# First feed-forward block: Pool's last gate-times-value product written with fixed counts after the loop

A Trainium2 kernel in raw Bass, reviewed for correctness before it was run.

## The reference

~~~python
import math
import jax, jax.numpy as jnp
from jax import lax
import numpy as np
D_MODEL = 1024
BATCH = 1
SEQ = 256
DEPTH = 1
CHUNK = 64
D_RNN = 1280
H_RNN = 16
RNN_BLOCK = D_RNN // H_RNN
CONV_A = 4
LRU_C = 8.0
H_ATT = 16
HEAD_DIM = 64
D_ATT = H_ATT * HEAD_DIM
Q_BLOCK = 128
D_FF = 3 * D_MODEL
CONV_F = 3
N_BRANCH = 2
D_IN = 2 * D_RNN + 3 * D_ATT + H_ATT + N_BRANCH * D_MODEL
RMS_EPS = 1e-6
def rms_norm(x, gain):
    xf = x.astype(jnp.float32)
    y = xf * lax.rsqrt(jnp.mean(xf * xf, axis=-1, keepdims=True) + RMS_EPS)
    return (y * gain.astype(jnp.float32)).astype(x.dtype)
def causal_dwconv(x, w, b):
    k_w, c = w.shape
    y = lax.conv_general_dilated(
        x, w[:, None, :].astype(x.dtype), window_strides=(1,), padding=[(k_w - 1, 0)],
        dimension_numbers=("NWC", "WIO", "NWC"), feature_group_count=c)
    return y + b.astype(x.dtype)
def rg_lru(xc, w_a, b_a, w_x, b_x, lam):
    bsz, s, _ = xc.shape
    xb = xc.reshape(bsz, s, H_RNN, RNN_BLOCK)
    r = jax.nn.sigmoid(jnp.einsum("bshi,hij->bshj", xb, w_a).reshape(bsz, s, D_RNN) + b_a)
    i = jax.nn.sigmoid(jnp.einsum("bshi,hij->bshj", xb, w_x).reshape(bsz, s, D_RNN) + b_x)
    log_a = -LRU_C * r.astype(jnp.float32) * jax.nn.softplus(-lam.astype(jnp.float32))
    a = jnp.exp(log_a)
    b_term = jnp.sqrt(-jnp.expm1(2.0 * log_a)) * (i * xc).astype(jnp.float32)
    def combine(left, right):
        a1, h1 = left
        a2, h2 = right
        return a1 * a2, a2 * h1 + h2
    _, h = lax.associative_scan(combine, (a, b_term), axis=1)
    return h.astype(xc.dtype)
def forgetting_attention(q, k, v, f_logit):
    bsz, s, _ = q.shape
    q = q.reshape(bsz, s, H_ATT, HEAD_DIM).transpose(0, 2, 1, 3)
    k = k.reshape(bsz, s, H_ATT, HEAD_DIM).transpose(0, 2, 1, 3)
    v = v.reshape(bsz, s, H_ATT, HEAD_DIM).transpose(0, 2, 1, 3)
    cum = jnp.cumsum(jax.nn.log_sigmoid(f_logit.astype(jnp.float32)), axis=1).transpose(0, 2, 1)
    scale = 1.0 / math.sqrt(HEAD_DIM)
    outs = []
    for blk in range(s // Q_BLOCK):
        qs, qe = blk * Q_BLOCK, (blk + 1) * Q_BLOCK
        sc = jnp.einsum("bhqd,bhkd->bhqk", q[:, :, qs:qe], k[:, :, :qe]).astype(jnp.float32) * scale
        sc = sc + cum[:, :, qs:qe, None] - cum[:, :, None, :qe]
        allowed = jnp.arange(qe)[None, :] <= jnp.arange(qs, qe)[:, None]
        sc = jnp.where(allowed, sc, -jnp.inf)
        p = jax.nn.softmax(sc, axis=-1).astype(v.dtype)
        outs.append(jnp.einsum("bhqk,bhkd->bhqd", p, v[:, :, :qe]))
    o = jnp.concatenate(outs, axis=2)
    return o.transpose(0, 2, 1, 3).reshape(bsz, s, D_ATT)
def first_inputs(seed: int = 0) -> dict:
    key = jax.random.key(seed)
    ks = jax.random.split(key, 24)
    f32 = jnp.float32
    nrm = lambda k, shape, fan_in: jax.random.normal(k, shape, f32) * (fan_in ** -0.5)
    gain = lambda k: 1.0 + 0.05 * jax.random.normal(k, (DEPTH, D_MODEL), f32)
    small = lambda k, shape: 0.01 * jax.random.normal(k, shape, f32)
    u = jax.random.uniform(ks[9], (DEPTH, D_RNN), f32, 0.9, 0.999)
    a0 = u ** (1.0 / LRU_C)
    lru_lambda = jnp.log(a0) - jnp.log1p(-a0)
    return {
        "x": jax.random.normal(ks[0], (BATCH, SEQ, D_MODEL), f32),
        "mix_norm_pre": gain(ks[1]),
        "mix_norm_post": gain(ks[2]),
        "w_in": nrm(ks[3], (DEPTH, D_MODEL, D_IN), D_MODEL),
        "conv_a_w": nrm(ks[4], (DEPTH, CONV_A, D_RNN), CONV_A),
        "conv_a_b": small(ks[5], (DEPTH, D_RNN)),
        "w_rg_a": nrm(ks[6], (DEPTH, H_RNN, RNN_BLOCK, RNN_BLOCK), RNN_BLOCK),
        "b_rg_a": small(ks[7], (DEPTH, D_RNN)),
        "w_rg_x": nrm(ks[8], (DEPTH, H_RNN, RNN_BLOCK, RNN_BLOCK), RNN_BLOCK),
        "b_rg_x": small(ks[10], (DEPTH, D_RNN)),
        "lru_lambda": lru_lambda,
        "b_forget": jax.random.uniform(ks[11], (DEPTH, H_ATT), f32, 1.0, 4.0),
        "b_merge": small(ks[12], (DEPTH, N_BRANCH, D_MODEL)),
        "w_proj_a": nrm(ks[13], (DEPTH, D_RNN, D_MODEL), D_RNN),
        "w_proj_b": nrm(ks[14], (DEPTH, D_ATT, D_MODEL), D_ATT),
        "w_out": nrm(ks[15], (DEPTH, D_MODEL, D_MODEL), D_MODEL),
        "ffn_norm_pre": gain(ks[16]),
        "ffn_norm_post": gain(ks[17]),
        "w_up": nrm(ks[18], (DEPTH, D_MODEL, 2 * D_FF), D_MODEL),
        "conv_f_w": nrm(ks[19], (DEPTH, CONV_F, 2 * D_FF), CONV_F),
        "conv_f_b": small(ks[20], (DEPTH, 2 * D_FF)),
        "w_down": nrm(ks[21], (DEPTH, D_FF, D_MODEL), D_FF),
    }
def first_block(x, mix_norm_pre, mix_norm_post, w_in, conv_a_w, conv_a_b, w_rg_a, b_rg_a,
              w_rg_x, b_rg_x, lru_lambda, b_forget, b_merge, w_proj_a, w_proj_b, w_out,
              ffn_norm_pre, ffn_norm_post, w_up, conv_f_w, conv_f_b, w_down):
    offs = np.cumsum([D_RNN, D_RNN, D_ATT, D_ATT, D_ATT, H_ATT, D_MODEL]).tolist()
    for layer in range(DEPTH):
        h = rms_norm(x, mix_norm_pre[layer])
        proj = jnp.einsum("bsd,de->bse", h, w_in[layer])
        xa, ga, q, k, v, f_logit, g_a, g_b = jnp.split(proj, offs, axis=-1)
        xc = causal_dwconv(xa, conv_a_w[layer], conv_a_b[layer])
        hr = rg_lru(xc, w_rg_a[layer], b_rg_a[layer], w_rg_x[layer], b_rg_x[layer], lru_lambda[layer])
        y_a = jax.nn.gelu(ga) * hr
        y_b = forgetting_attention(q, k, v, f_logit + b_forget[layer])
        merged = (jax.nn.sigmoid(g_a + b_merge[layer, 0]) * jnp.einsum("bse,ed->bsd", y_a, w_proj_a[layer])
                  + jax.nn.sigmoid(g_b + b_merge[layer, 1]) * jnp.einsum("bse,ed->bsd", y_b, w_proj_b[layer]))
        mix_out = jnp.einsum("bsd,de->bse", merged, w_out[layer])
        x = x + rms_norm(mix_out, mix_norm_post[layer])
        h = rms_norm(x, ffn_norm_pre[layer])
        up = jnp.einsum("bsd,df->bsf", h, w_up[layer])
        up = causal_dwconv(up, conv_f_w[layer], conv_f_b[layer])
        gate, val = jnp.split(up, 2, axis=-1)
        ffn_out = jnp.einsum("bsf,fd->bsd", jax.nn.gelu(gate) * val, w_down[layer])
        x = x + rms_norm(ffn_out, ffn_norm_post[layer])
    return x
DEPTH_2 = 2
N_MIXERS = 2
N_A_LAYERS = (DEPTH_2 + 1) // 2
N_B_LAYERS = DEPTH_2 // 2
HGRN_EXPAND = 128
HGRN_HEADS = D_MODEL // HGRN_EXPAND
HGRN_FDIM = HGRN_HEADS * HGRN_EXPAND
HGRN_IDIM = D_MODEL // HGRN_HEADS
HGRN_CHUNK = 64
ATTN_HEADS = 8
ATTN_HEAD_DIM = D_MODEL // ATTN_HEADS
MOBA_BLOCK = 256
MOBA_TOPK = 3
MOBA_QCHUNK = 32
REL_BUCKETS = 32
REL_MAX_DISTANCE = 1024
D_FF_2 = -(-(8 * D_MODEL) // (3 * 256)) * 256
def rms_norm_2(x, g):
    xf = x.astype(jnp.float32)
    y = xf * lax.rsqrt(jnp.mean(xf * xf, axis=-1, keepdims=True) + RMS_EPS)
    return (y * g.astype(jnp.float32)).astype(x.dtype)
def t5_bucket(dist):
    n = jnp.maximum(dist, 0)
    max_exact = REL_BUCKETS // 2
    nf = jnp.maximum(n, max_exact).astype(jnp.float32)
    large = max_exact + (jnp.log(nf / max_exact) / math.log(REL_MAX_DISTANCE / max_exact)
                         * (REL_BUCKETS - max_exact)).astype(jnp.int32)
    large = jnp.minimum(large, REL_BUCKETS - 1)
    return jnp.where(n < max_exact, n, large)
def hgrn2_mixer(h, w_in, w_out, lb, out_norm):
    b_, s_, _ = h.shape
    f32 = jnp.float32
    proj = h @ w_in
    q, fz, inp, og = jnp.split(proj, [HGRN_FDIM, 2 * HGRN_FDIM, 2 * HGRN_FDIM + D_MODEL], axis=-1)
    q = jax.nn.silu(q.astype(f32))
    lbf = lb.astype(f32)
    f = lbf + (1.0 - lbf) * jax.nn.sigmoid(fz.astype(f32))
    k = 1.0 - f
    logf = jnp.log(f)
    nc = s_ // HGRN_CHUNK
    def to_chunks(t, d):
        return t.reshape(b_, nc, HGRN_CHUNK, HGRN_HEADS, d).transpose(1, 0, 3, 2, 4)
    qc = to_chunks(q, HGRN_EXPAND)
    kc = to_chunks(k, HGRN_EXPAND)
    gc = to_chunks(logf, HGRN_EXPAND)
    ic = to_chunks(inp.astype(f32), HGRN_IDIM)
    causal = jnp.tril(jnp.ones((HGRN_CHUNK, HGRN_CHUNK), dtype=bool))
    def step(state, xs):
        qb, kb, gb, ib = xs
        cum = jnp.cumsum(gb, axis=2)
        diff = cum[:, :, :, None, :] - cum[:, :, None, :, :]
        decay = jnp.exp(jnp.where(causal[:, :, None], diff, -jnp.inf))
        scores = jnp.einsum('bhtn,bhsn,bhtsn->bhts', qb, kb, decay)
        o = (jnp.einsum('bhts,bhsd->bhtd', scores, ib)
             + jnp.einsum('bhtn,bhnd->bhtd', qb * jnp.exp(cum), state))
        last = cum[:, :, -1:, :]
        state = (state * jnp.exp(last[:, :, 0, :, None])
                 + jnp.einsum('bhsn,bhsd->bhnd', kb * jnp.exp(last - cum), ib))
        return state, o
    s0 = jnp.zeros((b_, HGRN_HEADS, HGRN_EXPAND, HGRN_IDIM), f32)
    _, o = lax.scan(step, s0, (qc, kc, gc, ic))
    o = o.transpose(1, 0, 3, 2, 4).reshape(b_, s_, D_MODEL)
    o = rms_norm_2(o, out_norm) * jax.nn.sigmoid(og.astype(f32))
    return (o.astype(h.dtype) @ w_out).astype(h.dtype)
def moba_mixer(h, w_in, w_out, rel_table):
    b_, s_, _ = h.shape
    f32 = jnp.float32
    nh, dh = ATTN_HEADS, ATTN_HEAD_DIM
    q, k, v = jnp.split(h @ w_in, 3, axis=-1)
    heads = lambda t: t.reshape(b_, s_, nh, dh).transpose(0, 2, 1, 3)
    q, k, v = heads(q), heads(k), heads(v)
    nb = -(-s_ // MOBA_BLOCK)
    pad = nb * MOBA_BLOCK - s_
    kp = jnp.pad(k, ((0, 0), (0, 0), (0, pad), (0, 0)))
    vp = jnp.pad(v, ((0, 0), (0, 0), (0, pad), (0, 0)))
    kb = kp.reshape(b_, nh, nb, MOBA_BLOCK, dh)
    vb = vp.reshape(b_, nh, nb, MOBA_BLOCK, dh)
    kmean = jnp.mean(kb.astype(f32), axis=3)
    scale = dh ** -0.5
    nqc = s_ // MOBA_QCHUNK
    qch = q.reshape(b_, nh, nqc, MOBA_QCHUNK, dh).transpose(2, 0, 1, 3, 4)
    bi = jnp.arange(b_)[:, None, None, None]
    hi = jnp.arange(nh)[None, :, None, None]
    table_t = rel_table.T
    topk = min(MOBA_TOPK, nb)
    kk = topk * MOBA_BLOCK
    def chunk(args):
        c, qb = args
        q0 = c * MOBA_QCHUNK
        qpos = q0 + jnp.arange(MOBA_QCHUNK)
        j = q0 // MOBA_BLOCK
        gate = jnp.einsum('bhqd,bhnd->bhqn', qb.astype(f32), kmean)
        gate = jnp.where(jnp.arange(nb) < j, gate, -jnp.inf)
        _, sel = lax.top_k(gate, topk)
        sel_ok = jnp.arange(topk) < j
        ks = kb[bi, hi, sel]
        vs = vb[bi, hi, sel]
        s_sel = jnp.einsum('bhqd,bhqkpd->bhqkp', qb, ks).astype(f32) * scale
        kpos_sel = sel[..., None] * MOBA_BLOCK + jnp.arange(MOBA_BLOCK)
        bias_sel = table_t[hi[..., None], t5_bucket(qpos[:, None, None] - kpos_sel)]
        s_sel = jnp.where(sel_ok[:, None], s_sel + bias_sel.astype(f32), -jnp.inf)
        kown = lax.dynamic_slice_in_dim(kp, j * MOBA_BLOCK, MOBA_BLOCK, axis=2)
        vown = lax.dynamic_slice_in_dim(vp, j * MOBA_BLOCK, MOBA_BLOCK, axis=2)
        dist_own = qpos[:, None] - (j * MOBA_BLOCK + jnp.arange(MOBA_BLOCK))[None, :]
        bias_own = rel_table[t5_bucket(dist_own)].transpose(2, 0, 1).astype(f32)
        s_own = jnp.einsum('bhqd,bhpd->bhqp', qb, kown).astype(f32) * scale + bias_own
        s_own = jnp.where(dist_own >= 0, s_own, -jnp.inf)
        logits = jnp.concatenate([s_sel.reshape(b_, nh, MOBA_QCHUNK, kk), s_own], axis=-1)
        p = jax.nn.softmax(logits, axis=-1).astype(vb.dtype)
        p_sel = p[..., :kk].reshape(b_, nh, MOBA_QCHUNK, topk, MOBA_BLOCK)
        p_own = p[..., kk:]
        return (jnp.einsum('bhqkp,bhqkpd->bhqd', p_sel, vs)
                + jnp.einsum('bhqp,bhpd->bhqd', p_own, vown))
    o = lax.map(chunk, (jnp.arange(nqc), qch))
    o = o.transpose(1, 0, 3, 2, 4).reshape(b_, s_, D_MODEL)
    return (o @ w_out).astype(h.dtype)
def swiglu(h, w13, w2):
    g, u = jnp.split(h @ w13, 2, axis=-1)
    return ((jax.nn.silu(g) * u) @ w2).astype(h.dtype)
def second_inputs(seed: int = 0) -> dict:
    key = jax.random.key(seed)
    ks = jax.random.split(key, 14)
    nrm = lambda k, shape, fan_in: jax.random.normal(k, shape, jnp.float32) * (fan_in ** -0.5)
    gain = lambda k, shape: 1.0 + 0.02 * jax.random.normal(k, shape, jnp.float32)
    return {
        "x": jax.random.normal(ks[0], (BATCH, SEQ, D_MODEL), jnp.float32),
        "norm_mix": gain(ks[1], (DEPTH_2, D_MODEL)),
        "norm_ffn": gain(ks[2], (DEPTH_2, D_MODEL)),
        "hgrn_w_in": nrm(ks[3], (N_A_LAYERS, D_MODEL, 2 * HGRN_FDIM + 2 * D_MODEL), D_MODEL),
        "hgrn_lb_logits": 1.0 + 0.1 * jax.random.normal(ks[4], (N_A_LAYERS + 1, HGRN_FDIM), jnp.float32),
        "hgrn_out_norm": gain(ks[5], (N_A_LAYERS, D_MODEL)),
        "hgrn_w_out": nrm(ks[6], (N_A_LAYERS, D_MODEL, D_MODEL), D_MODEL),
        "moba_w_in": nrm(ks[7], (N_B_LAYERS, D_MODEL, 3 * D_MODEL), D_MODEL),
        "moba_w_out": nrm(ks[8], (N_B_LAYERS, D_MODEL, D_MODEL), D_MODEL),
        "rel_bias_table": 0.5 * jax.random.normal(ks[9], (REL_BUCKETS, ATTN_HEADS), jnp.float32),
        "ffn_w13": nrm(ks[10], (DEPTH_2, D_MODEL, 2 * D_FF_2), D_MODEL),
        "ffn_w2": nrm(ks[11], (DEPTH_2, D_FF_2, D_MODEL), D_FF_2),
        "final_norm": gain(ks[12], (D_MODEL,)),
    }
def second_block(x, norm_mix, norm_ffn, hgrn_w_in, hgrn_lb_logits, hgrn_out_norm, hgrn_w_out,
              moba_w_in, moba_w_out, rel_bias_table, ffn_w13, ffn_w2, final_norm):
    lb_all = jnp.cumsum(jax.nn.softmax(hgrn_lb_logits.astype(jnp.float32), axis=0), axis=0)[:N_A_LAYERS]
    h = x
    for layer in range(DEPTH_2):
        y = rms_norm_2(h, norm_mix[layer])
        idx = layer // N_MIXERS
        if layer % N_MIXERS == 0:
            y = hgrn2_mixer(y, hgrn_w_in[idx], hgrn_w_out[idx], lb_all[idx], hgrn_out_norm[idx])
        else:
            y = moba_mixer(y, moba_w_in[idx], moba_w_out[idx], rel_bias_table)
        h = h + y
        h = h + swiglu(rms_norm_2(h, norm_ffn[layer]), ffn_w13[layer], ffn_w2[layer])
    return rms_norm_2(h, final_norm)
def setup_inputs(seed=0):
    out = dict(first_inputs(seed))
    for name, value in second_inputs(seed + 1).items():
        if name != "x":
            out[name + "_2"] = value
    return out
def reference(
    x, mix_norm_pre, mix_norm_post, w_in, conv_a_w, conv_a_b, w_rg_a, b_rg_a, w_rg_x, b_rg_x,
    lru_lambda, b_forget, b_merge, w_proj_a, w_proj_b, w_out, ffn_norm_pre, ffn_norm_post, w_up,
    conv_f_w, conv_f_b, w_down, norm_mix_2, norm_ffn_2, hgrn_w_in_2, hgrn_lb_logits_2,
    hgrn_out_norm_2, hgrn_w_out_2, moba_w_in_2, moba_w_out_2, rel_bias_table_2, ffn_w13_2,
    ffn_w2_2, final_norm_2,
):
    x = first_block(
        x, mix_norm_pre, mix_norm_post, w_in, conv_a_w, conv_a_b, w_rg_a, b_rg_a, w_rg_x,
        b_rg_x, lru_lambda, b_forget, b_merge, w_proj_a, w_proj_b, w_out, ffn_norm_pre,
        ffn_norm_post, w_up, conv_f_w, conv_f_b, w_down,
    )
    return second_block(
        x, norm_mix_2, norm_ffn_2, hgrn_w_in_2, hgrn_lb_logits_2, hgrn_out_norm_2, hgrn_w_out_2,
        moba_w_in_2, moba_w_out_2, rel_bias_table_2, ffn_w13_2, ffn_w2_2, final_norm_2,
    )
_drawn_inputs = setup_inputs
def setup_inputs(seed=0):
    import zlib
    import numpy as np
    out = dict(_drawn_inputs(seed))
    spreads = {}
    factors = {'b_rg_a': 8.0,
     'b_rg_x': 8.0,
     'b_merge': 8.0,
     'conv_f_b': 5.976,
     'norm_mix_2': 6.742,
     'norm_ffn_2': 4.567,
     'hgrn_lb_logits_2': 8.0,
     'hgrn_out_norm_2': 8.0,
     'final_norm_2': 2.832}
    for name, (base, spread) in spreads.items():
        noise = np.random.default_rng([zlib.crc32(name.encode()), seed]).standard_normal(out[name].shape)
        drawn = base * np.exp(spread * noise) if base else spread * noise
        out[name] = __import__('jax').numpy.asarray(drawn.astype(out[name].dtype))
    for name, factor in factors.items():
        out[name] = (out[name] * factor).astype(out[name].dtype)
    return out
~~~

## The kernel before

This version failed with a data race:

~~~text
RaceCondition: Single-core race (core 0)
READ(work) without proper synchronization with prior op WRITE(work) which is Pool instruction #169, but this READ is only synchronized with Pool instructions through #167.
Prior Instruction I-4160 :  PL TensorTensor wait:S[taps_done]>=12 out=[dt.float32@work_set+2560:[[20992, 128], [1, 256]]] in=[dt.float32@work_set+2048:[[20992, 128], [1, 256]], dt.float32@work_set+1280:[[20992, 128], [1, 256]]] op=AluOpType.mult  update:S[pair_free]++1
Current Instruction I-4162 :  PL TensorCopy wait:S[pair_free]>=3 out=[dt.float32r@u_two_set+11264:[[12288, 128], [1, 256]]] in=[dt.float32@work_set+2560:[[20992, 128], [1, 256]]]  update:S[u_hi_ready]++1
~~~

Parts that the change does not touch are left out, as marked.

~~~python
from contextlib import ExitStack
import concourse.bass as bass
from concourse import mybir
F32 = mybir.dt.float32
F32R = mybir.dt.float32r
I32 = mybir.dt.int32
ACT = mybir.ActivationFunctionType
ALU = mybir.AluOpType
AX = mybir.AxisListType
P = 128
S = 256
D = 1024
C = D // P
D_RNN = 1280
R = D_RNN // P
RNN_BLOCK = 80
H_FOX, DH_FOX = 16, 64
H_MOBA, DH_MOBA = 8, 128
BUCKETS = 32
F1 = 3 * D // P
F2 = 2816 // P
EPS = 1e-6
LRU_C = 8.0
NEG = -1.0e30
TINY = 1.0e-18
BLK = 8
RING = 4
BANKS = 4
HI_AHEAD, LO_AHEAD = 4, 3
PHASES = [("xa", R, R), ("v", C, C), ("gates", 8, 0), ("ga", R, R), ("qk", 2 * C, 2 * C), ("sa", C, C), ("sb", C, C),
# ... lines 31 to 34 left out
PART, TILE = {}, {}
# ... lines 36 to 39 left out
PARTS, TILES = _p, _t
GATE_IN = [[0, 1], [0, 1, 2], [1, 2, 3], [2, 3, 4], [3, 4]]
GATE_PARTS = [[0, 1, 2], [3, 4]]
COLS, NCOL = {}, 0
# ... lines 44 to 49 left out
EXT = 3 * P
LEVELS, TAKEN = 8, 6
UNITS = 82
def build(nc, stream, par_d, x_d, wf_d, table_d, onehot_d, ident_d, mask_d, lmask_d, out_d):
    scr = nc.dram_tensor("bias_rows", [H_MOBA, P, EXT], F32, kind="Internal")
    row = nc.dram_tensor("bias_row", [H_MOBA, EXT], F32, kind="Internal")
    with ExitStack() as ctx:
        def sb(name, shape, dt=F32):
            return ctx.enter_context(nc.sbuf_tensor(name, shape, dt))
        def sem(name):
            return ctx.enter_context(nc.semaphore(name))
# ... lines 61 to 65 left out
        F = sb("work", [P, UNITS, S])
# ... lines 67 to 77 left out
        bank = [ctx.enter_context(nc.psum_tensor(f"bank{i}", [P, 512], F32)) for i in range(8)]
        def flat(ap):
            return ap.rearrange("p u t -> p (u t)")
        h_hi, h_lo = h_two[:, :, 0, :], h_two[:, :, 1, :]
        u_hi, u_lo = u_two[:, :, 0, :], u_two[:, :, 1, :]
        X = F[:, 52:60, :]
        RSTD = F[:, 81, :]
        SQT, ACC, SQL = F[:, 24, :], F[:, 25, :], F[:, 26, :]
        M = F[:, 12:20, :]
        SQ, HT = F[:, 60:68, :], F[:, 32:40, :]
# ... lines 88 to 90 left out
        XA, GA, XC = F[:, 0:10, :], F[:, 0:10, :], F[:, 10:20, :]
        QZ = [F[:, 20:28, :], F[:, 52:60, :]]
        KZ, V = [F[:, 28:36, :], F[:, 44:52, :]], F[:, 36:44, :]
        WF_TWO = u_two[:, 2 * R + 2, :, :].rearrange("p z t -> p (z t)")[:, 0:3 * C * H_FOX].rearrange(
            "p (c z f) -> p c z f", c=C, z=3)
        CUM_ROW = [KZ[0][DH_FOX:DH_FOX + 1, :, :], KZ[1][0:1, :, :]]
        SGA, SGB = F[:, 44:52, :], F[:, 52:60, :]
        RG, IG, ASQ = F[:, 60:70, :], F[:, 70:80, :], att_pt[:, :, 0:S]
        PRA, PRB = F[:, 70:78, :], F[:, 28:36, :]
        LOW = F[:, 27:31, :]
        UB, YB, GB, PB, GR = F[:, 0:4, :], F[:, 4:8, :], F[:, 8:10, :], F[:, 10:12, :], F[:, 0:2, :]
        FG, CUM, KK, QS = F[:, 0:8, :], F[:, 8:16, :], F[:, 16:24, :], F[:, 24:32, :]
        INP, OG = F[:, 32:40, :], F[:, 40:48, :]
        LM = flat(F[:, 48:51, :]).bitcast(I32).rearrange("p (l z j) -> p l z j", l=TAKEN, z=2)
        EB = [F[:, 0:8, :], F[:, 60:68, :]]
        PD = F[:, 68:76, :]
        PX = F[:, 76:80, :].rearrange("p u (z t) -> p (u z) t", z=2)
        ONES_ROW = F[:, 80, :]
        OH = F[:, 16:24, :]
        CK, LK = KK, OG
        def toks(ap):
            return flat(ap).rearrange("p (z c t) -> p z c t", z=2, c=C)
        U_CUM, U_KK, U_CK, U_QS, U_PD, U_EB = 8, 16, 16, 24, 68, (0, 60)
# ... lines 114 to 130 left out
        H_REV, RSTD_REV = u_two[:, 2 * C:3 * C, :, 0:P], F[:, 51, 0:P]
        h_turned, rstd_turned = sem("h_turned"), sem("rstd_turned")
        FG_T, CUM_T, KK_T, CK_T, QS_T, PD_T = (toks(x) for x in (FG, CUM, KK, CK, QS, PD))
        EB_T = [toks(x) for x in EB]
        MQ, MK, MV = F[:, 0:8, :], F[:, 8:16, :], F[:, 32:40, :]
        BIAS = flat(F[:, 68:80, :]).rearrange("p (h e) -> p h e", h=H_MOBA)
# ... lines 137 to 142 left out
        RCOL = der[:, 64:66]
        D_TINY = 66
# ... lines 145 to 159 left out
        f_mm, f_ln, cum_ready, cumt_mm, cumt_ready, k_zero, cum_rows, qz_one = (
            sem(n) for n in ("f_mm", "f_ln", "cum_ready", "cum_t_mm", "cum_t_ready", "keys_zeroed", "cum_rows_in",
                             "queries_all_one"))
        tap_done, taps_done, xch_ready, xcl_ready = (
            sem(n) for n in ("tap_done", "taps_done", "xc_hi_ready", "xc_lo_ready"))
        gates_evac, ix_done, tanh_done, decay_done, gain_done, root_done, scan_done, ya_done, yah, yal = (
            sem(n) for n in ("gates_evac", "ix_done", "tanh_done", "decay_done", "gain_done", "root_done",
# ... lines 167 to 170 left out
        merged, mh, ml = sem("merged"), sem("merged_hi"), sem("merged_lo")
        pair_free, gate_ready, uh_ready, ul_ready = (
            sem(n) for n in ("pair_free", "gate_ready", "u_hi_ready", "u_lo_ready"))
        f_ready, k_ready, logf_ready, hcum_ready = sem("f_ready"), sem("k_ready"), sem("logf_ready"), sem("hcum_ready")
        pd_zero, one_row = sem("pd_zeroed"), sem("ones_row_ready")
# ... lines 176 to 200 left out
        NORMS = {n: i for i, n in enumerate(["mix", "post", "ffn", "post2", "n0", "o", "f0", "n1", "f1", "final"])}
        X_SRC = {"ffn": (x_ready, 0), "n0": (x_ready, C), "f0": (x_ready, 2 * C), "n1": (evacuated, TILE["down1"]),
                 "f1": (evacuated, TILE["mo"]), "final": (evacuated, TILE["down2"])}
        PAIR_SUMS = ["mix", "ffn", "n0"]
        POOL_SUMS = ["post", "post2", "o", "f0", "n1", "f1", "final"]
        LAST_BY_ACT = ["post", "post2", "final"]
        NEXT = {"mix": "mix_pre", "ffn": "ffn_pre", "n0": "norm_mix", "f0": "norm_ffn", "n1": "norm_mix",
                "f1": "norm_ffn"}
        GAIN0 = {"mix": 0, "ffn": 0, "n0": 0, "f0": 0, "n1": C, "f1": C}
        PA_PARTS = [range((R * t - 1) // BLK + 1 if t else 0, (R * t + R - 1) // BLK + 1) for t in range(C)]
        SCANS = {}
# ... lines 212 to 217 left out
        HALVES = {"up1": 0, "up2": 2 * F2}
        H_COUNT = {n: 8 * i for i, n in enumerate(["mix", "ffn", "n0", "f0", "n1", "f1"])}
        @block.sync
        def _(sp):
# ... lines 222 to 230 left out
            def load(i, c):
# ... lines 232 to 234 left out
                sp.dma_start(raw[:, c % RING, :], src).then_inc(landed[c % RING], 16)
            with sp.Fori(1, 1 + loops) as i:
                for c in range(RING):
                    load(i, c)
# ... lines 239 to 241 left out
        def _(act):
            A = nc.scalar.activation
# ... lines 244 to 291 left out
            def conv_high(p):
                for t in (2 * p, 2 * p + 1):
                    act.wait_ge(taps_done, t + 1)
                    A(u_hi[:, t, :], XC[:, t, :], ACT.Copy).then_inc(xch_ready, 1)
            for p in range(R // 2):
                pair = (2 * p, 2 * p + 1)
# ... lines 298 to 373 left out
            def lru_out(t):
                act.wait_ge(ya_done, t + 1)
                A(u_hi[:, R + t, :], GA[:, t, :], ACT.Copy).then_inc(yah, 1)
            def exps(n):
                b = n % 2
# ... lines 379 to 387 left out
            def head_out(n, t):
                act.wait_ge(pv_mm, n + 1)
                A(u_hi[:, t, :], bank[7][:, 0:S], ACT.Copy).then_inc(y_hi, 1)
            def merge_gate(n):
                act.wait_ge(evacuated, TILE["sa"] + n + 1)
# ... lines 393 to 444 left out
            def up_tiles(i, first=False):
                A(touch, touch, ACT.Gelu_apprx_tanh)
                for p in range(2):
# ... lines 448 to 450 left out
                    act.wait_ge(evacuated, lin(i, 4, TILE["up"] + 2 * p + 2))
                    act.wait_ge(pair_free, lin(i, 2, p + 1))
                    for j in (2 * p, 2 * p + 1):
                        A(YB[:, j, :], UB[:, j, :], ACT.Identity, scale=dcol("fconv_w", i * 4 + (2 * 2 * F1 + j)),
                          bias=dcol("fconv_b", i * 4 + j)).then_inc(u_conv, 1)
                    if p == 1 or not first:
                        multiplied(PART["up"] + 2 * p + 1, i, 4)
                        hi(i, 4, PART["up"] + 2 * p + 1 + HI_AHEAD)
                    act.wait_ge(taps_done, lin(i, 4, R + 2 * p + 1))
                    A(GB[:, p, :], YB[:, 2 * p, :], ACT.Gelu_apprx_tanh).then_inc(gate_ready, 1)
            up_tiles(0, first=True)
            with act.Fori(1, 2 * F1 // 4) as i:
                up_tiles(i)
            for j in range(F1):
# ... lines 465 to 476 left out
                if j == 0:
                    act.wait_ge(pair_free, 2 + F1)
                    A(u_hi[:, F1 - 1, :], PB[:, 1, :], ACT.Copy).then_inc(uh_ready, 1)
            for c in range(C):
                split("n0", c)
# ... lines 482 to 549 left out
            def head_out_hi(c):
                act.wait_ge(o_gated, c + 1)
                A(u_hi[:, c, :], OH[:, c, :], ACT.Copy).then_inc(oh_hi, 1)
                A(SQ[:, c, :], bank[5 + c % 3][:, 0:S], ACT.Square).then_inc(o_sq, 1)
            head_out_hi(0)
# ... lines 555 to 574 left out
            def swiglu(name):
                with act.Fori(0, 2 * F2 // 4) as i:
                    A(touch, touch, ACT.Silu)
                    for j in range(4):
                        multiplied(PART[name] + j, i, 4)
                        low_half(TILE[name] + j)
                        if j % 2:
                            act.wait_ge(evacuated, lin(i, 4, TILE[name] + j))
                            A(GB[:, j // 2, :], GR[:, j // 2, :], ACT.Silu).then_inc(gate_ready, 1)
                        hi(i, 4, PART[name] + j + HI_AHEAD)
            rms("o")
# ... lines 586 to 642 left out
        def _(dve):
            v = nc.vector
            chain = Chain(dve, dve_step)
            def lo(i, m, c):
# ... lines 647 to 650 left out
                v.tensor_tensor(w_lo[:, slot, :], raw[:, slot, :], w_hi[:, slot, :].bitcast(F32),
                                ALU.subtract).then_inc(lo_ready, 1)
            def multiplied(c, i=0, m=0):
                dve.wait_ge(part_done, lin(i, m, c + 1))
# ... lines 655 to 663 left out
            def h_low(norm, c):
                dve.wait_ge(hh_ready, H_COUNT[norm] + c + 1)
                v.scalar_tensor_tensor(out=h_lo[:, c, :], in0=X[:, c, :], scalar=col(NEXT[norm], GAIN0[norm] + c),
                                       in1=h_hi[:, c, :].bitcast(F32), op0=ALU.mult,
                                       op1=ALU.subtract).then_inc(hl_ready, 1)
            def normed(dst, t):
                v.tensor_tensor(dst, out_of(t), RSTD, ALU.mult).then_inc(evacuated, 1)
# ... lines 671 to 706 left out
            def stage_parameters():
                l0, l1 = (par[:, COLS["lb"] + C * r:COLS["lb"] + C * r + C] for r in range(2))
                chain.wait(v.tensor_tensor(der[:, D_LB:D_LB + C], l0, l1, ALU.max))
                for r, l in enumerate((l0, l1)):
                    v.tensor_tensor(der[:, D_E + C * r:D_E + C * r + C], l, der[:, D_LB:D_LB + C],
                                    ALU.subtract).then_inc(der_ready, 1)
            def forget_weights():
                dve.wait_ge(wf_in, 16)
# ... lines 715 to 717 left out
                v.tensor_tensor(WF_TWO[:, :, 2:3, :], w, WF_TWO[:, :, 0:1, :].bitcast(F32),
                                ALU.subtract).then_inc(wf_split, 1)
            def taps(p):
                pair = (2 * p, 2 * p + 1)
                for j in (1, 2, 3):
                    for t in pair:
# ... lines 724 to 727 left out
                        ins = v.scalar_tensor_tensor(out=XC[:, t, j:S], in0=XA[:, t, 0:S - j],
                                                     scalar=col("conv_w", (3 - j) * R + t), in1=XC[:, t, j:S],
                                                     op0=ALU.mult, op1=ALU.add)
                        ins.then_inc(taps_done if j == 3 else tap_step, 1)
            for p in range(R // 2):
                for t in (2 * p, 2 * p + 1):
# ... lines 734 to 761 left out
            def forget_sums():
                dve.wait_ge(f_ln, 1)
                z, az = att_s[0:H_FOX, 0, 0:S], att_s[0:H_FOX, 1, 0:S]
                chain.wait(v.tensor_scalar(z, z, 0.0, None, ALU.min))
                chain.wait(v.tensor_tensor(az, az, z, ALU.subtract))
                chain.wait(v.memset(z, 1.0))
                v.tensor_tensor_scan(ncum[:, :], z, az, 0.0, ALU.mult, ALU.add).then_inc(cum_ready, 1)
# ... lines 769 to 798 left out
            def lru_lo(t):
                dve.wait_ge(yah, t + 1)
                v.tensor_tensor(u_lo[:, R + t, :], GA[:, t, :], u_hi[:, R + t, :].bitcast(F32),
                                ALU.subtract).then_inc(yal, 1)
            def maxima(n):
                b = n % 2
# ... lines 805 to 817 left out
            def head_low(t, count):
                dve.wait_ge(y_hi, count)
                v.tensor_tensor(u_lo[:, t, :], bank[7][:, 0:S], u_hi[:, t, :].bitcast(F32),
                                ALU.subtract).then_inc(y_lo, 1)
            def fox_shift(n):
                b = n % 2
# ... lines 824 to 883 left out
            def merged_low(t):
                dve.wait_ge(mh, t + 1)
                v.tensor_tensor(h_lo[:, t, :], PRA[:, t, :], h_hi[:, t, :].bitcast(F32), ALU.subtract).then_inc(ml, 1)
            for t in range(C):
                for n in PA_PARTS[t]:
# ... lines 889 to 900 left out
            def up_pair(i, p, first=False, second=False):
# ... lines 902 to 907 left out
                for j in pair:
                    dve.wait_ge(u_conv, lin(i, 4, j + 1))
                    v.scalar_tensor_tensor(out=YB[:, j, 1:S], in0=UB[:, j, 0:S - 1],
                                           scalar=dcol("fconv_w", lin(i, 4, 2 * F1 + j)), in1=YB[:, j, 1:S],
                                           op0=ALU.mult, op1=ALU.add).then_inc(tap_done, 1)
                for j in pair:
                    dve.wait_ge(tap_done, lin(i, 4, j + 1))
                    v.scalar_tensor_tensor(out=YB[:, j, 2:S], in0=UB[:, j, 0:S - 2],
                                           scalar=dcol("fconv_w", lin(i, 4, j)), in1=YB[:, j, 2:S],
                                           op0=ALU.mult, op1=ALU.add).then_inc(taps_done, 1)
                if not second:
                    lo(i, 4, PART["up"] + (3 if first else pair[1]) + LO_AHEAD)
# ... lines 920 to 923 left out
            up_pair(0, 1, second=True)
            with dve.Fori(1, 2 * F1 // 4) as i:
                up_pair(i, 0)
                up_pair(i, 1)
            dve.wait_ge(gate_ready, F1)
            dve.wait_ge(taps_done, R + 2 * F1)
            dve.wait_ge(pair_free, 1 + F1)
            v.tensor_tensor(PB[:, 1, :], GB[:, 1, :], YB[:, 3, :], ALU.mult).then_inc(pair_free, 1)
            for j in range(F1):
                step("down", j)
                if j == 0:
                    dve.wait_ge(uh_ready, F1)
                    dve.wait_ge(ul_ready, F1 - 1)
                    v.tensor_tensor(u_lo[:, F1 - 1, :], PB[:, 1, :], u_hi[:, F1 - 1, :].bitcast(F32),
                                    ALU.subtract).then_inc(ul_ready, 1)
                t = j // 3
                if j % 3 == 2 and t < C - 1:
# ... lines 941 to 981 left out
            def args_later(l):
                v.tensor_tensor(packed_queries(U_EB[l % 2], l), later(U_CUM, l), middle(U_CUM, l),
                                ALU.subtract).then_inc(arg_ready, 1)
            def args_earlier(l):
                v.tensor_tensor(packed_keys(U_EB[l % 2], l), middle(U_CUM, l), early(U_CK, l),
                                ALU.subtract).then_inc(arg_ready, 1)
            def level_args(l):
                dve.wait_ge(lev_mm, 2 * (l - 1))
                if l == LEVELS:
                    v.tensor_tensor(EB_T[0][:, 0, :, :], CUM_T[:, 0, :, P - 1:P].to_broadcast([P, C, P]),
                                    CK_T[:, 0, :, :], ALU.subtract).then_inc(arg_ready, 1)
                else:
                    args_later(l)
# ... lines 995 to 1024 left out
            dve.wait_ge(logk_ready, 1)
            v.tensor_tensor(CK, CUM, LK, ALU.subtract).then_inc(ck_ready, 1)
            dve.wait_ge(ck_ready, 1)
            args_earlier(2)
# ... lines 1029 to 1053 left out
            def head_lo(c):
                dve.wait_ge(oh_hi, c + 1)
                v.tensor_tensor(u_lo[:, c, :], OH[:, c, :], u_hi[:, c, :].bitcast(F32),
                                ALU.subtract).then_inc(oh_lo, 1)
            gated(0)
            for c in range(1, C):
# ... lines 1060 to 1096 left out
            def swiglu(name, norm, pairs0):
                step(name, 0)
                rstd(norm)
                def pair_tile(i, j, first=False):
                    if j % 2 == 0:
                        dve.wait_ge(pair_free, lin(i, 2, pairs0 + j // 2 + 1))
                    dst = YB[:, j, :] if j % 2 else GR[:, j // 2, :]
                    dve.wait_ge(low_out, lin(i, 4, LOW_BEFORE[name] + j + 1))
                    v.tensor_tensor(dst, out_of(TILE[name] + j), LOW[:, (TILE[name] + j) % BANKS, :],
# ... lines 1106 to 1110 left out
                for j in range(4):
                    pair_tile(0, j, j == 0)
                with dve.Fori(1, 2 * F2 // 4) as i:
                    for j in range(4):
                        pair_tile(i, j)
# ... lines 1116 to 1128 left out
                for j, (a, e) in enumerate([(0, P), (P, EXT)]):
                    v.scalar_tensor_tensor(out=att_s[:, b, a:e], in0=bank[4 + b][:, a:e], scalar=DH_MOBA ** -0.5,
                                           in1=BIAS[:, h, a:e], op0=ALU.mult, op1=ALU.add).then_inc(s_evac, 1)
            dve.wait_ge(bias_masked, 1)
            dve.wait_ge(evacuated, TILE["mqk"])
            for s in range(2 * C):
                step("mqk", s)
                h = (s - 2) // 2
                if s % 2 and s >= 3:
                    probabilities(H_FOX + (s - 3) // 2)
                if s % 2 == 0 and s >= 6:
                    head_low(h - 2, C + h - 1)
                multiplied(PART["mqk"] + s)
                normed((MK if s % 2 else MQ)[:, s // 2, :], TILE["mqk"] + s)
                if s % 2 == 0 and s >= 2:
                    moba_shift(h)
                    maxima(H_FOX + h)
            head_low(5, C + 6)
            moba_shift(7)
            maxima(H_FOX + 7)
            probabilities(H_FOX + 7)
            head_low(6, C + 7)
            head_low(7, C + 8)
            add_branch("mo", 1, "f1")
            swiglu("up2", "f1", F1 + F2)
            add_branch("down2", 3, "final")
            rstd("final")
            for c in range(C):
                if c % 4 != 3:
                    dve.wait_ge(fin_scaled, c + 1)
                    v.tensor_tensor(HT[:, c, :], HT[:, c, :], RSTD, ALU.mult).then_inc(ht_ready, 1)
        @block.gpsimd
        def _(pool):
            g = nc.gpsimd
            chain = Chain(pool, pool_step)
            def pair_sums(norm):
                for c in range(1, C, 2):
                    pool.wait_ge(sq_ready, C * PAIR_SUMS.index(norm) + c + 1)
                    g.tensor_tensor(SQ[:, c, :], SQ[:, c, :], SQ[:, c - 1, :], ALU.add).then_inc(pair_sum, 1)
                    if c == 3:
                        pool.wait_ge(pair_sum, 5 * PAIR_SUMS.index(norm) + 2)
                        g.tensor_tensor(SQ[:, 3, :], SQ[:, 3, :], SQ[:, 1, :], ALU.add).then_inc(pair_sum, 1)
            pool.wait_ge(x_in[1], 16)
            pool.dma_start(onehot, onehot_d).then_inc(tab_in, 16)
            pool.dma_start(table, table_d).then_inc(tab_in, 16)
            pool.dma_start(wf[:, :], wf_d).then_inc(wf_in, 16)
            pool.dma_start(ident[:, :], ident_d).then_inc(cst_in, 16)
            pool.dma_start(mask[:, :], mask_d).then_inc(cst_in, 16)
            g.memset(ONES_ROW, 1.0).then_inc(one_row, 1)
            pair_sums("mix")
            for t in range(R):
                pool.wait_ge(xch_ready, t + 1)
                g.tensor_tensor(u_lo[:, t, :], XC[:, t, :], u_hi[:, t, :].bitcast(F32),
                                ALU.subtract).then_inc(xcl_ready, 1)
            pool.wait_ge(ext_ready, 1)
            pool.dma_start(bass.AP(tensor=row, offset=0, ap=[[EXT, H_MOBA], [1, EXT]]), ext).then_inc(row_out, 16)
            pool.wait_ge(hh_ready, C)
            pool.wait_ge(hl_ready, C)
            for k in KZ:
                g.memset(k, 0.0).then_inc(k_zero, 1)
            for q in QZ:
                g.memset(q, 1.0).then_inc(qz_one, 1)
            pool.wait_ge(k_zero, 2)
            pool.wait_ge(cum_ready, 1)
            for o in range(2):
                pool.dma_start(CUM_ROW[o], ncum[o:H_FOX:2, :]).then_inc(cum_rows, 16)
            for t in range(R):
                pool.wait_ge(gates_evac, t + 1)
                pool.wait_ge(xcl_ready, R)
                g.tensor_tensor(IG[:, t, :], IG[:, t, :], XC[:, t, :], ALU.mult).then_inc(ix_done, 1)
            for t in range(R):
                pool.wait_ge(decay_done, t + 1)
                if t >= 2:
                    pool.wait_ge(gain_done, t - 1)
                g.tensor_tensor(ASQ[:, t % 2, :], RG[:, t, :], RG[:, t, :], ALU.mult).then_inc(square_done, 1)
                pool.wait_ge(evacuated, TILE["ga"] + t + 1)
                g.tensor_tensor(GA[:, t, :], GA[:, t, :], RSTD, ALU.mult).then_inc(ga_normed, 1)
            pool.wait_ge(root_done, 1)
            for t in range(R + 2):
                if t < R:
                    g.tensor_tensor(IG[:, t, :], IG[:, t, :], XC[:, t, :], ALU.mult).then_inc(b_done, 1)
                if t >= 2:
                    pool.wait_ge(scan_done, t - 1)
                    pool.wait_ge(gelu_done, 1)
                    g.tensor_tensor(GA[:, t - 2, :], GA[:, t - 2, :], XC[:, t - 2, :], ALU.mult).then_inc(ya_done, 1)
            pool.wait_ge(row_out, 16)
            pool.dma_start(bass.AP(tensor=scr, offset=0, ap=[[P * EXT, H_MOBA], [EXT, P], [1, EXT]]),
                           bass.AP(tensor=row, offset=0, ap=[[EXT, H_MOBA], [0, P], [1, EXT]])).then_inc(ext_out, 16)
            pool.wait_ge(merged, C)
            pool.dma_start(X, x_d).then_inc(x_back, 16)
            pool.dma_start(LM, lmask_d).then_inc(lm_in, 16)
            pool.wait_ge(ml, C)
            g.memset(PD, 0.0).then_inc(pd_zero, 1)
            for pair in range(2):
                g.memset(PB[:, pair, 0:1], 0.0).then_inc(pair_free, 1)
            def squares(norm, src, count, n0):
                N = C - 1 if norm in LAST_BY_ACT else C
                for c in range(N):
                    pool.wait_ge(count, n0 + c + 1)
                    if c == 0:
                        chain.wait(g.tensor_tensor(ACC, src[:, c, :], src[:, c, :], ALU.mult))
                    else:
                        chain.wait(g.tensor_tensor(SQT, src[:, c, :], src[:, c, :], ALU.mult))
                        ins = g.tensor_tensor(ACC, ACC, SQT, ALU.add)
                        if c < N - 1:
                            chain.wait(ins)
                        else:
                            ins.then_inc(acc_ready, 1)
            def products(i, pair, pairs0, tiles_ready, t0):
                pool.wait_ge(gate_ready, lin(i, 2, pairs0 + pair + 1))
                pool.wait_ge(tiles_ready, lin(i, 4, t0 + 2 * pair + 2))
                g.tensor_tensor(PB[:, pair, :], GB[:, pair, :], YB[:, 2 * pair + 1, :], ALU.mult).then_inc(pair_free, 1)
                pool.wait_ge(pair_free, lin(i, 2, 2 + pairs0 + pair + 1))
                dst_h, dst_l = u_hi[:, bass.ds(i * 2 + pair, 1), :], u_lo[:, bass.ds(i * 2 + pair, 1), :]
                g.tensor_copy(dst_h, PB[:, pair:pair + 1, :]).then_inc(uh_ready, 1)
                pool.wait_ge(uh_ready, lin(i, 2, pairs0 + pair + 1))
                g.tensor_tensor(dst_l, PB[:, pair:pair + 1, :], dst_h.bitcast(F32), ALU.subtract).then_inc(ul_ready, 1)
            def swiglu(name, pairs0):
                with pool.Fori(0, F2 // 2) as i:
                    for pair in range(2):
                        products(i, pair, pairs0, evacuated, TILE[name])
            squares("post", M, evacuated, TILE["wo"])
            with pool.Fori(0, F1 // 2 - 1) as i:
                for pair in range(2):
                    products(i, pair, 0, taps_done, R)
            with pool.Fori(F1 // 2 - 1, F1 // 2) as i:
                products(i, 0, 0, taps_done, R)
            squares("post2", M, evacuated, TILE["down"])
            for c in range(C):
                pool.wait_ge(hl_ready, H_COUNT["n0"] + c + 1)
                g.tensor_copy(H_REV[:, c, :, :], h_two[:, c, :, P:S][:, :, ::-1]).then_inc(h_turned, 1)
            pool.wait_ge(rstd_ready, NORMS["n0"] + 1)
            g.tensor_copy(RSTD_REV, RSTD[:, P:S][:, ::-1]).then_inc(rstd_turned, 1)
            pool.wait_ge(o_sq, 2)
            g.tensor_tensor(ACC, SQ[:, 0, :], SQ[:, 1, :], ALU.add).then_inc(o_sum, 1)
            for c in range(2, C):
                pool.wait_ge(o_sq, c + 1)
                pool.wait_ge(o_sum, c - 1)
                g.tensor_tensor(ACC, ACC, SQ[:, c, :], ALU.add).then_inc(acc_ready if c == C - 1 else o_sum, 1)
            pool.wait_ge(sq_ready, C * len(PAIR_SUMS) + 2)
            g.tensor_tensor(ACC, SQ[:, 0, :], SQ[:, 1, :], ALU.add).then_inc(o_sum, 1)
            for c in range(2, C):
                pool.wait_ge(sq_ready, C * len(PAIR_SUMS) + c + 1)
                pool.wait_ge(o_sum, C - 2 + c - 1)
                g.tensor_tensor(ACC, ACC, SQ[:, c, :], ALU.add).then_inc(acc_ready if c == C - 1 else o_sum, 1)
            swiglu("up1", F1)
            pool.wait_ge(ext_out, 16)
            for j, (a, e) in enumerate([(0, P), (P, EXT)]):
                pool.dma_start(BIAS[:, :, a:e], bass.AP(tensor=scr, offset=255 - P * j,
                               ap=[[EXT - 1, P], [P * EXT, H_MOBA], [1, e - a]])).then_inc(bias_in, 16)
            squares("n1", X, *X_SRC["n1"])
            squares("f1", X, *X_SRC["f1"])
            swiglu("up2", F1 + F2)
            squares("final", X, *X_SRC["final"])
            pool.wait_ge(rstd_ready, NORMS["final"] + 1)
            pool.wait_ge(fin_scaled, C)
            for c in range(3, C, 4):
                g.tensor_tensor(HT[:, c, :], HT[:, c, :], RSTD, ALU.mult).then_inc(ht_pool, 1)
        @block.tensor
        def _(pe):
            mm = nc.tensor.matmul
            def three(t, slot, b, r_two, start, stop, wide=False):
                s = slice(b * P, (b + 1) * P)
                if wide:
                    pair, own = bank[t % BANKS][:, :], bank[t % BANKS][:, 0:S]
                    both = r_two.rearrange("p z t -> p (z t)")
                    if not stop:
                        mm(pair, w_hi[:, slot, s], both, start=start, stop=False)
                    last = mm(own, w_lo[:, slot, s], r_two[:, 0, :], start=False, stop=False)
                    if stop:
                        last = mm(pair, w_hi[:, slot, s], both, start=False, stop=True)
                    return last
                out = bank[t % BANKS][:, 0:S] if isinstance(t, int) else t
                mm(out, w_hi[:, slot, s], r_two[:, 0, :], start=start, stop=False)
                mm(out, w_hi[:, slot, s], r_two[:, 1, :], start=False, stop=False)
                return mm(out, w_lo[:, slot, s], r_two[:, 0, :], start=False, stop=stop)
            def free_bank(i, m, t):
                if t >= BANKS or not isinstance(i, int):
                    pe.wait_ge(evacuated, lin(i, m, t - BANKS + 1))
            def tile(i, c, t, x_two=h_two, low=None, n0=0, blocks=range(BLK), wide=False):
                if blocks[0] == 0:
                    pe.wait_ge(lo_ready, lin(i, 4, c + 1))
                    free_bank(i, 4, t)
                for b in blocks:
                    if low is not None:
                        pe.wait_ge(low, n0 + b + 1)
                    last = three(t, c % RING, b, x_two[:, b, :, :], b == 0, b == BLK - 1, wide)
                if blocks[-1] == BLK - 1:
                    last.then_inc(part_done, 1)
            def tiles(c, t, n, x_two=h_two, wide=False):
                with pe.Fori(0, n // 4) as i:
                    for j in range(4):
                        tile(i, c + j, t + j, x_two, wide=wide)
            def stat(norm, columns=False):
                pe.wait_ge(acc_ready, POOL_SUMS.index(norm) + 1)
                last = mm(bank[4][:, 0:S], ones[:, :], ACC, start=True, stop=norm not in LAST_BY_ACT)
                if norm in LAST_BY_ACT:
                    pe.wait_ge(last_sq, LAST_BY_ACT.index(norm) + 1)
                    last = mm(bank[4][:, 0:S], ones[:, :], SQL, start=False, stop=True)
                if columns:
                    for tok in range(2):
                        last = mm(bank[4][:, S + tok:S + tok + 1], ACC[:, tok * P:(tok + 1) * P], ones[:, 0:1],
                                  start=True, stop=True)
                last.then_inc(stat_done, 1)
            def keep_clock(n):
                for _ in range(n):
                    mm(bank[5][:, S:S + P], ones[:, :], ones[:, :], start=True, stop=True)
            def pair_stat(norm):
                for n, b in ((3, 3), (4, 5), (5, 7)):
                    pe.wait_ge(pair_sum, 5 * PAIR_SUMS.index(norm) + n)
                    last = mm(bank[4][:, 0:S], ones[:, :], SQ[:, b, :], start=(b == 3), stop=(b == C - 1))
                last.then_inc(stat_done, 1)
            def columns(norm):
                pe.wait_ge(rstd_ready, NORMS[norm] + 1)
                if norm == "n0":
                    pe.wait_ge(rstd_turned, 1)
                for tok in range(2):
                    row = RSTD_REV[0:1, :] if tok and norm == "n0" else RSTD[0:1, tok * P:(tok + 1) * P]
                    last = mm(bank[4][:, S + tok:S + tok + 1], row, ones[0:1, 0:1], start=True, stop=True)
                last.then_inc(col_mm, 1)
            def after_norm(norm, name, n, wide=False):
                c, t = PART[name], TILE[name]
                lead = 5 if norm == "f0" else 0
                def block(b, j):
                    pe.wait_ge(hl_ready, H_COUNT[norm] + b + 1)
                    last = three(t + j, (c + j) % RING, b, h_two[:, b, :, :], b == 0, b == BLK - 1, wide)
                    if b == BLK - 1:
                        last.then_inc(part_done, 1)
                pe.wait_ge(lo_ready, c + 1)
                free_bank(0, 0, t + 1)
                for b in range(lead):
                    block(b, 0)
                pe.wait_ge(lo_ready, c + 2)
                for b in range(lead):
                    block(b, 1)
                for b in range(lead, BLK):
                    for j in range(2):
                        block(b, j)
                stat(norm)
                for j in (2, 3):
                    tile(0, c + j, t + j, wide=wide)
                tiles(c + 4, t + 4, n - 4, wide=wide)
            def after_branch(norm, name, n):
                c, t = PART[name], TILE[name]
                def square(b):
                    pe.wait_ge(sq_ready, C * PAIR_SUMS.index(norm) + b + 1)
                    return mm(bank[4][:, 0:S], ones[:, :], SQ[:, b, :], start=(b == 0), stop=(b == C - 1))
                pe.wait_ge(lo_ready, c + 3)
                free_bank(0, 0, t + 2)
                for b in range(BLK):
                    pe.wait_ge(hl_ready, H_COUNT[norm] + b + 1)
                    for j in range(3):
# ... lines 1381 to 1405 left out
            def down(name, KT, n0):
                for j in range(24):
# ... lines 1408 to 1411 left out
                    for b in range(min(BLK, KT - BLK * (j % 3))):
                        k = BLK * (j % 3) + b
                        if j < 3:
                            pe.wait_ge(ul_ready, n0 + k + 1)
                        last = three(t, c % RING, b, u_two[:, k, :, :], k == 0, k == KT - 1, j // 3 < C - 1)
                    last.then_inc(part_done, 1)
# ... lines 1418 to 1662 left out
def bucket_of(dist):
    import math
    import numpy as np
    exact = BUCKETS // 2
    n = np.maximum(dist, 0)
# ... lines 1668 to 1671 left out
def kernel(**inputs):
    import numpy as np
    import concourse.bacc as bacc
    from concourse.bass_utils import run_bass_kernel_spmd
    a = {k: np.asarray(x) for k, x in inputs.items()}
# ... lines 1677 to 1751 left out
    aps = [nc.dram_tensor("in_" + n, x.shape, mybir.dt.from_np(x.dtype), kind="ExternalInput").ap()
           for n, x in arrays.items()]
    out = nc.dram_tensor("out", (P, C, S), F32, kind="ExternalOutput").ap()
# ... lines 1755 to 1759 left out
~~~

## The change

The first feed-forward block has 24 products. Pool makes pairs 0 to 22 and Vector and Scalar share pair 23. Pair 22 used to sit in a one-trip `pool.Fori(F1 // 2 - 1, F1 // 2)`, where its waits came out with the loop offset missing. The change writes pair 22 as straight code with integer counts and integer indices, so that each wait names the increment it needs.

~~~diff
--- before.py
+++ after.py
@@ -1250,10 +1250,16 @@
             squares("post", M, evacuated, TILE["wo"])
             with pool.Fori(0, F1 // 2 - 1) as i:
                 for pair in range(2):
                     products(i, pair, 0, taps_done, R)
-            with pool.Fori(F1 // 2 - 1, F1 // 2) as i:
-                products(i, 0, 0, taps_done, R)
+            n = F1 - 2
+            pool.wait_ge(gate_ready, n + 1)
+            pool.wait_ge(taps_done, R + 2 * n + 2)
+            g.tensor_tensor(PB[:, 0, :], GB[:, 0, :], YB[:, 1, :], ALU.mult).then_inc(pair_free, 1)
+            pool.wait_ge(pair_free, 2 + n + 1)
+            g.tensor_copy(u_hi[:, n, :], PB[:, 0, :]).then_inc(uh_ready, 1)
+            pool.wait_ge(uh_ready, n + 1)
+            g.tensor_tensor(u_lo[:, n, :], PB[:, 0, :], u_hi[:, n, :].bitcast(F32), ALU.subtract).then_inc(ul_ready, 1)
             squares("post2", M, evacuated, TILE["down"])
             for c in range(C):
                 pool.wait_ge(hl_ready, H_COUNT["n0"] + c + 1)
                 g.tensor_copy(H_REV[:, c, :, :], h_two[:, c, :, P:S][:, :, ::-1]).then_inc(h_turned, 1)
~~~

## The check

The check is the build for the chip, then a run in the instruction-level simulator with its race detector on. The run must end, and the outputs must be finite and agree with the reference within bounds. The ways it can end:

A. it passes
B. a data race: two accesses to the same memory (SBUF, PSUM or DRAM) that nothing orders, a PSUM bank conflict among them
C. a semaphore race: a wait that different increments can meet, or an increment or clear that is not ordered with a wait and can change what the wait sees
D. deadlock or hang: instructions wait on each other for ever, whether the build finds the cycle, the simulator stops, or the run times out
E. NaN or inf turns up in an output or on the way
F. wrong values: finite, but they differ from the reference by more than the check allows
G. a read of memory that was never written or still holds another tile's data, or an access out of bounds
H. the build refuses the kernel: no space, an operand or instruction that the hardware rules do not allow, or a check of the builder such as low-precision accumulation
I. the chip stops the program with an error

## The review, before the run

**The reported race.** The message shows `S[pair_free]>=3` and `S[taps_done]>=12`, while the destination `u_two_set+11264` is slot 22 (11264 / 512). The index had the offset and the waits did not. That fits `lin`, whose body is left out, dropping an integer `i`. In the new code n = 22:
- `gate_ready >= 23`: Scalar gives two per trip, and the 23rd is pair 22's gate.
- `taps_done >= 56`: R + 4·11 + 2, the value tile `YB[:, 1, :]` of the last trip.
- `pair_free >= 25`: two memsets, 22 loop products and this product.
- `uh_ready >= 23`: 22 loop copies and this copy.

The only other increment of `pair_free` in this phase is Vector's pair 23. It follows `dve.wait_ge(pair_free, 1 + F1)`, which is 25. A value of 25 therefore proves Pool's product, and the reported race is closed.

**Buffers.**
- `PB[:, 1, :]`: Vector overwrites it after `pair_free >= 25`, which is Pool's pair-22 product. Pool's reads for pair 21 come before that product in Pool order. Safe.
- `GB` and `YB`: Scalar waits `pair_free >= lin(i, 2, p + 1)`, which is 23 and 24 on the last trip. Those are pairs 20 and 21 consumed. Safe.
- `u_hi[:, 22, :]` and `u_lo[:, 22, :]`: written by Pool and read by TensorE after `ul_ready >= 23`. Safe if that count means what it should.
- Slot 23: Scalar writes the high half, and Vector waits `uh_ready >= 24` before the low half. TensorE gets both through `ul_ready >= 24`. Safe.

**Totals handed to the next phase.** `pair_free` ends at 26, `uh_ready` at 24 and `ul_ready` at 24. `swiglu("up1", F1)` then expects 27, 25 and 25 for its first pair, so the counts agree.

**Semaphores with two incrementing engines.**
- `pair_free`: Pool, then Vector behind a wait for 25. Ordered.
- `ul_ready`: Pool gives 23, and Vector waits `ul_ready >= F1 - 1` before giving the 24th. Ordered.
- `uh_ready`: Pool gives 23 and Scalar gives one, from `A(u_hi[:, F1 - 1, :], PB[:, 1, :], ACT.Copy).then_inc(uh_ready, 1)`. Scalar's only visible guard is `act.wait_ge(pair_free, 2 + F1)`, which is 26.

A value of 26 proves Vector's product, and through it Pool's pair-22 **product**. It does not prove Pool's pair-22 **copy**. After `pair_free` reaches 25 there are two free-running branches. Pool issues its copy and adds to `uh_ready`. Vector multiplies, Scalar copies, and Scalar adds to `uh_ready`.

If Scalar's increment lands first, `uh_ready` goes from 22 to 23. Then `pool.wait_ge(uh_ready, n + 1)` passes while `u_hi[:, 22, :]` is still being written, and the subtraction may read stale data. Vector's wait for 24 needs both increments and is sound; Pool's wait for 23 is not.

By likely durations Pool's single copy beats a Vector product followed by a Scalar copy, so values would come out right. The order is still luck, and a check on semaphore ordering should refuse it. A Scalar wait for `uh_ready >= F1 - 1` before its copy would close it. Twelve lines before Scalar's copy are hidden; ring upkeep there would not order it after Pool's copy, since the first `down` part needs only `ul_ready >= 8`.

**Deadlock.** Vector needs 24 gates and Pool's pair 22. Scalar needs Vector's product. TensorE's third `down` part needs the 24th low half. No cycle is visible.

**Shapes, dtypes, numerics.** `u_hi[:, n, :]` is [128, 256] like `PB[:, 0, :]`, and the bitcast to F32 keeps the width. The arithmetic is unchanged. The name `n` collides with nothing in the Pool function.

**Least trusted place:** `uh_ready`, incremented by Pool and Scalar without an order, against Pool's wait for 23.

Chances: A 35%, B 5%, C 51%, D 3%, E 1%, F 2%, G 1%, H 1%, I 1%.

Forecast: C

## The result

The version failed with a semaphore race.

~~~text
SemaphoreRace: Activation (I-942) increments semaphore 180:u_hi_ready from 23 to 24 and is not ordered after Pool (I-4159)'s wait for it >= 23, which can be met by Pool (I-4157) (incremented it to 23) and also by this update: on hardware the wait may pass after either.
~~~

## The repair

A later version passed the same check. Against the failing version:

~~~diff
--- before.py
+++ after.py
@@ -470,18 +470,19 @@
                 elif j % 3 == 2:
                     low_half(TILE["down"] + j // 3)
                 if j == 0:
                     norm_tables()
                 if j == F1 - 1:
                     rms("post2")
                 hi(0, 0, PART["down"] + j + HI_AHEAD)
                 if j == 0:
                     act.wait_ge(pair_free, 2 + F1)
+                    act.wait_ge(ul_ready, F1 - 1)
                     A(u_hi[:, F1 - 1, :], PB[:, 1, :], ACT.Copy).then_inc(uh_ready, 1)
             for c in range(C):
                 split("n0", c)
             multiplied(PART["hf"])
             hi(0, 0, PART["hf"] + HI_AHEAD)
             rms("n0")
             multiplied(PART["hf"] + 1)
             hi(0, 0, PART["hf"] + 1 + HI_AHEAD)
             for t in range(C):
@@ -921,19 +922,19 @@
             step("up", 1)
             rstd("ffn")
             up_pair(0, 0, first=True)
             up_pair(0, 1, second=True)
             with dve.Fori(1, 2 * F1 // 4) as i:
                 up_pair(i, 0)
                 up_pair(i, 1)
             dve.wait_ge(gate_ready, F1)
             dve.wait_ge(taps_done, R + 2 * F1)
-            dve.wait_ge(pair_free, 1 + F1)
+            dve.wait_ge(uh_ready, F1 - 1)
             v.tensor_tensor(PB[:, 1, :], GB[:, 1, :], YB[:, 3, :], ALU.mult).then_inc(pair_free, 1)
             for j in range(F1):
                 step("down", j)
                 if j == 0:
                     dve.wait_ge(uh_ready, F1)
                     dve.wait_ge(ul_ready, F1 - 1)
                     v.tensor_tensor(u_lo[:, F1 - 1, :], PB[:, 1, :], u_hi[:, F1 - 1, :].bitcast(F32),
                                     ALU.subtract).then_inc(ul_ready, 1)
                 t = j // 3
~~~

## Which parts matter

Each of these was run through the same check:

- only the part of the repair at lines 479 to 479 (from `A(u_hi[:, F1 - 1, :], PB[:, 1, :], ACT.Copy).then_inc(uh_ready, 1)`) of the failing version: passed the check
- only the part of the repair at lines 930 to 930 (from `dve.wait_ge(pair_free, 1 + F1)`) of the failing version: passed the check

## Why

**The lines.** Pool's new straight code has n = F1 - 2 = 22. It copies with `g.tensor_copy(u_hi[:, n, :], PB[:, 0, :]).then_inc(uh_ready, 1)`, then waits with `pool.wait_ge(uh_ready, n + 1)`, then subtracts. Scalar adds to the same semaphore with `A(u_hi[:, F1 - 1, :], PB[:, 1, :], ACT.Copy).then_inc(uh_ready, 1)`.

**The count.** F1 is 24, so `pool.Fori(0, F1 // 2 - 1)` makes 11 trips of two pairs and `uh_ready` reaches 22. Two increments remain in this phase: Pool's copy of pair 22 and Scalar's copy of pair 23. Either could bring the value to 23, and Pool waits for 23. Those are the two updates in the message: Pool (I-4157) to 23 and Activation (I-942) to 24, against Pool (I-4159)'s wait for at least 23.

**What ordered them.** Scalar waits `act.wait_ge(pair_free, 2 + F1)`, which is 26. The 26th increment is Vector's product, which waits `dve.wait_ge(pair_free, 1 + F1)`, which is 25. The 25th increment is Pool's product of pair 22, which comes before Pool's copy. From there two chains run freely:
- Pool: `pair_free` at 25, then the copy, then `uh_ready` plus one.
- Vector and Scalar: `pair_free` at 25, then the product, then Scalar's copy, then `uh_ready` plus one.

In the simulated run Pool came first, as the message's numbers show. No line forced that. Had Scalar come first, Pool's wait would have passed on Scalar's increment and shown nothing about Pool's own copy.

**The repair.** Each half passed alone, so for the check either is sufficient and neither is necessary.
- `act.wait_ge(ul_ready, F1 - 1)` makes Scalar wait for 23 low halves. Vector's increment of `ul_ready` comes after `dve.wait_ge(uh_ready, F1)`, which needs Scalar's increment, so the 23 are all Pool's. The 23rd comes from the subtraction behind Pool's wait. Scalar's increment therefore falls after the wait itself.
- `dve.wait_ge(uh_ready, F1 - 1)` holds Vector's product until 23 high halves exist. Scalar cannot have added yet, since it needs that product, so the 23rd is Pool's copy. Scalar's increment then always finds the semaphore at 23. The replaced wait for `pair_free` at 25 is implied, since Pool's copy stands behind its own wait for 25.

Both add a real order and do not merely silence the check. With both present, one is redundant.

**What is not involved.** The fixed counts for `gate_ready`, `taps_done` and `pair_free` in the new code are unchanged by the repair. The earlier `RaceCondition` had waits without the loop offset (`pair_free` at 3, `taps_done` at 12); the passing versions do not show it.

**Not settled.** Whether the version before the change also held this semaphore race is not shown, because it stopped at the data race first. Whether the values of the failing version were right is not shown either. Scalar waiting for `uh_ready` at F1 - 1, as the review suggested, is not run.

## On a chip

Harm on a chip is not shown: an early pass would need Vector's product and Scalar's copy to finish before Pool's copy, and if Pool's own order did not protect the read, the subtraction could then take an incomplete `u_hi[:, 22, :]` and give a wrong low half. The Trainium skill's "GPSIMD Engine Reference" says consecutive Pool instructions are no barrier between cores, but its stale read concerns partitions that a different core wrote. Here both instructions cover the same 128 partitions, and the page does not settle that case.

## The review in hindsight

The review forecast C and named the pair of increments that the tool reported. The step that decided it was asking what `pair_free` at 26 proves: "It does not prove Pool's pair-22 **copy**." It followed each guard back to the instruction that increments the semaphore and saw that the chain left Pool one instruction too early. It also told Vector's wait for 24, which needs every increment, from Pool's wait for 23, which does not.

One step went further than its support: "the subtraction may read stale data". The copy and the subtraction are both Pool instructions over the same partitions, and the review did not ask whether Pool's own order already protects that read. The checker's complaint does not depend on the answer.

## What to carry to other kernels

When two engines add to one counting semaphore, ask of every wait below the final total which subsets of increments can meet it. Where the wait is not meant to count the other engine's increment, check that this increment is ordered after the intended increment or after the wait; here either order passed the check alone. A guard proves at least the instruction that carries its increment and what that instruction itself waited for, but not what comes later: waiting for a product says nothing of the copy that follows it on the same engine. Repeat the count whenever wait values in a loop's tail are rewritten.
